# A change to a kernel

A Trainium2 kernel in raw Bass. Each change is traced through the code before it is run; then its result is given, and at the end why.

## The inputs

From the reference program:

~~~python
D_MODEL = 1024
BATCH = 1
SEQ = 256
DEPTH = 2
DEC_BATCH = 8
DEC_SEQ = 8
PAST_LEN = 2048
PAGE_SIZE = 128
MIX_WIDTH = D_MODEL
SGU_HEADS = 4
SGU_WIDTH = MIX_WIDTH // 2
SGU_HEAD_DIM = SGU_WIDTH // SGU_HEADS
CHUNK = 128
POOL_WINDOWS = (2, 4, 8, 16)
POOL_GROUPS = len(POOL_WINDOWS)
POOL_WIDTH = MIX_WIDTH - SGU_WIDTH
POOL_GROUP_DIM = POOL_WIDTH // POOL_GROUPS
POOL_BUF = max(POOL_WINDOWS) - 1
IN_WIDTH = 2 * SGU_WIDTH + POOL_WIDTH
D_FF = 7 * D_MODEL // 2
N_EXPERTS = 8
TOP_K = 2
N_DENSE = (DEPTH + 1) // 2
N_MOE = DEPTH // 2
EPS = 1e-6
kernel_name = 'hybrid_sgu_pool_adaln_decoder_step'
_drawn_inputs = setup_inputs
def setup_inputs(seed: int = 0) -> dict:
    key = jax.random.key(seed)
    ks = jax.random.split(key, 32)
    f32 = jnp.float32
    nrm = lambda k, shape, s: jax.random.normal(k, shape, f32) * s
    gain = lambda k, shape: 1.0 + nrm(k, shape, 0.02)
    return {
        'x_prompt': nrm(ks[0], (BATCH, SEQ, D_MODEL), 1.0),
        'x_sample': nrm(ks[1], (DEC_BATCH, DEC_SEQ, D_MODEL), 1.0),
        'state_pool': nrm(ks[2], (DEPTH, DEC_BATCH, POOL_BUF, POOL_WIDTH), 1.0),
        'c_prompt': nrm(ks[3], (BATCH, D_MODEL), 1.0),
        'c_sample': nrm(ks[4], (DEC_BATCH, D_MODEL), 1.0),
        'norm1_g': gain(ks[5], (DEPTH, D_MODEL)),
        'norm2_g': gain(ks[6], (DEPTH, D_MODEL)),
        'ada_w': nrm(ks[7], (DEPTH, D_MODEL, 6 * D_MODEL), 0.5 * D_MODEL ** -0.5),
        'ada_b': nrm(ks[8], (DEPTH, 6 * D_MODEL), 0.02),
        'w_in': nrm(ks[9], (DEPTH, D_MODEL, IN_WIDTH), D_MODEL ** -0.5),
        'v_norm_g': gain(ks[10], (DEPTH, SGU_WIDTH)),
        'v_norm_b': nrm(ks[11], (DEPTH, SGU_WIDTH), 0.02),
        'sgu_w': nrm(ks[12], (DEPTH, SGU_HEADS, CHUNK, CHUNK), CHUNK ** -0.5),
        'sgu_b': 1.0 + nrm(ks[13], (DEPTH, SGU_HEADS, CHUNK), 0.1),
        'pool_w': nrm(ks[14], (DEPTH, POOL_GROUPS, POOL_GROUP_DIM, POOL_GROUP_DIM), POOL_GROUP_DIM ** -0.5),
        'pool_scale': 1.0 + nrm(ks[15], (DEPTH, POOL_WIDTH), 0.1),
        'branch_a_g': gain(ks[16], (DEPTH, SGU_WIDTH)),
        'branch_b_g': gain(ks[17], (DEPTH, POOL_WIDTH)),
        'w_out': nrm(ks[18], (DEPTH, MIX_WIDTH, D_MODEL), MIX_WIDTH ** -0.5),
        'ffn_w1': nrm(ks[19], (N_DENSE, D_MODEL, D_FF), D_MODEL ** -0.5),
        'ffn_w3': nrm(ks[20], (N_DENSE, D_MODEL, D_FF), D_MODEL ** -0.5),
        'ffn_w2': nrm(ks[21], (N_DENSE, D_FF, D_MODEL), D_FF ** -0.5),
        'router_w': nrm(ks[22], (N_MOE, D_MODEL, N_EXPERTS), D_MODEL ** -0.5),
        'moe_w1': nrm(ks[23], (N_MOE, N_EXPERTS, D_MODEL, D_FF), D_MODEL ** -0.5),
        'moe_w3': nrm(ks[24], (N_MOE, N_EXPERTS, D_MODEL, D_FF), D_MODEL ** -0.5),
        'moe_w2': nrm(ks[25], (N_MOE, N_EXPERTS, D_FF, D_MODEL), D_FF ** -0.5),
        'final_g': gain(ks[26], (D_MODEL,)),
    }
def setup_inputs(seed=0):
    import zlib
    import numpy as np
    out = dict(_drawn_inputs(seed))
    spreads = {}
    factors = {'norm2_g': 3.449,
     'v_norm_g': 2.907,
     'v_norm_b': 2.82,
     'branch_a_g': 6.145,
     'branch_b_g': 6.316,
     'final_g': 2.777}
    for name, (base, spread) in spreads.items():
        noise = np.random.default_rng([zlib.crc32(name.encode()), seed]).standard_normal(out[name].shape)
        drawn = base * np.exp(spread * noise) if base else spread * noise
        out[name] = __import__('jax').numpy.asarray(drawn.astype(out[name].dtype))
    for name, factor in factors.items():
        out[name] = (out[name] * factor).astype(out[name].dtype)
    return out
~~~

## The kernel

This version passes the check below. Parts that the changes do not touch are left out, as marked.

~~~python
from contextlib import ExitStack
import numpy as np
import concourse.bass as bass
import concourse.mybir as mybir
F32 = mybir.dt.float32
F32R = mybir.dt.float32r
I32 = mybir.dt.int32
U32 = mybir.dt.uint32
ALU = mybir.AluOpType
ACT = mybir.ActivationFunctionType
AX = mybir.AxisListType
P = 128
D = 1024
KD = D // P
DEPTH = 2
NP_TOK = 256
NSEQ = 8
TS = 8
NS_TOK = NSEQ * TS
T = NP_TOK + NS_TOK
# ... lines 21 to 23 left out
ROWS = 1 + NSEQ
NMOD = 6 * KD
QROWS = 32
H = 4
# ... lines 28 to 32 left out
B = 512
KB = B // P
# ... lines 35 to 37 left out
NV = 84
R_N1, R_N2, R_ADAB, R_PS, R_AG, R_BG, R_FG = 0, 8, 16, 64, 68, 72, 76
RAW = 6
SPL = 3
EXTRA_MAX = 4
NI = E + EXTRA_MAX
AHEAD = 2
# ... lines 45 to 66 stand in the diff
for part in PARTS:
    if part[0] == "ada":
        for _ in range(part[1]):
# ... lines 70 to 77 left out
U_OF_PLAIN = [u for u, (plain, _) in enumerate(KIND) if plain]
U_OF_SPLIT = [u for u, (plain, _) in enumerate(KIND) if not plain]
U_MOE, S_MOE = len(KIND), n_split
# ... lines 81 to 87 stand in the diff
        'c_prompt': (1, D), 'c_sample': (NSEQ, D), 'norm1_g': (DEPTH, D), 'norm2_g': (DEPTH, D),
        'ada_w': (DEPTH, D, 6 * D), 'ada_b': (DEPTH, 6 * D), 'w_in': (DEPTH, D, 3 * HALF),
        'v_norm_g': (DEPTH, HALF), 'v_norm_b': (DEPTH, HALF), 'sgu_w': (DEPTH, H, P, P), 'sgu_b': (DEPTH, H, P),
        'pool_w': (DEPTH, H, P, P), 'pool_scale': (DEPTH, HALF), 'branch_a_g': (DEPTH, HALF),
        'branch_b_g': (DEPTH, HALF), 'w_out': (DEPTH, D, D), 'ffn_w1': (1, D, DFF), 'ffn_w3': (1, D, DFF),
        'ffn_w2': (1, DFF, D), 'router_w': (1, D, E), 'moe_w1': (1, E, D, DFF), 'moe_w3': (1, E, D, DFF),
        'moe_w2': (1, E, DFF, D), 'final_g': (D,),
    }
    out_shapes = [(1, NP_TOK, D), (NSEQ, TS, D), (DEPTH, 1, BUF, HALF), (DEPTH, NSEQ, BUF, HALF),
                  (DEPTH, 1, P, HALF), (DEPTH, NSEQ, TS, HALF)]
    d = {n: nc.dram_tensor(f"in_{n}", s, F32, kind="ExternalInput").ap() for n, s in shapes.items()}
    d['tok_rows'] = nc.dram_tensor("tok_rows", (T, D), F32, kind="Internal").ap()
    d['slot_rows'] = nc.dram_tensor("slot_rows", (P, NBLK), F32, kind="Internal").ap()
    d['mod_rows'] = nc.dram_tensor("mod_rows", (3, KD * ROWS, P), F32, kind="Internal").ap()
    d['item_rows'] = nc.dram_tensor("item_rows", (NI * P, D), F32, kind="Internal").ap()
# ... lines 103 to 105 left out
def write_program(nc, ctx, d, o):
    def sb(name, shape, dt=F32):
        return ctx.enter_context(nc.sbuf_tensor(name, shape, dt))
    def sem(name):
        return ctx.enter_context(nc.semaphore(name))
    vec = sb("vec", [P, DEPTH, NV])
# ... lines 112 to 114 left out
    raw = sb("raw", [P, RAW, KB, B])
# ... lines 116 to 143 left out
    sq = hf
# ... lines 145 to 147 left out
    mod = sb("mod", [P, DEPTH, NMOD, ROWS])
# ... lines 149 to 152 left out
    ones = sb("ones", [P, P])
# ... lines 154 to 228 left out
    mod_cols = [gain[:, 1, 1].rearrange("p k r -> p (k r)"),
                mod[:, 1, 3 * KD:4 * KD].rearrange("p k r -> p (k r)"),
                mod[:, 1, 5 * KD:6 * KD].rearrange("p k r -> p (k r)")]
    xrow = x[:].rearrange("p a b -> p (a b)")
    y0 = [htok[:, b, :] for b in range(NBLK)]
    y1 = [hrow[:, 0:D], hrow[:, D:2 * D], xrow[:, 0:D]]
    diag = hrow[:, 2 * D:2 * D + NBLK * P].rearrange("p (b t) -> p b t", t=P)
# ... lines 236 to 239 left out
    ps = ctx.enter_context(nc.psum_tensor("ps", [P, 8, 512], F32))
    raw_in = [sem(f"raw_in{i}") for i in range(RAW)]
    hi_ready = sem("hi_ready")
    lo_ready = sem("lo_ready")
# ... lines 244 to 256 left out
    half_in = [sem(f"half_in{i}") for i in range(RAW)]
# ... lines 258 to 265 left out
    mod_add = sem("mod_add")
    x_cp = sem("x_cp")
    x_new = sem("x_new")
# ... lines 269 to 274 stand in the diff
    sampled = sem("sampled")
    affine = sem("affine")
    hhi = sem("hhi")
# ... lines 278 to 378 left out
    def _(sp):
        def load(u, src, dst=None):
            if u >= RAW:
                plain, n = KIND[u - RAW]
                sp.wait_ge(plain_used if plain else lo_ready, n + 1)
            sp.dma_start(raw[:, u % RAW] if dst is None else dst, src).then_inc(raw_in[u % RAW], 16)
        def load_ada(g, i0, i1):
            l, part, _ = GROUPS[g]
            for i in range(i0, i1):
                u = U_OF_PLAIN[GROUP_AT[g] + i]
                if g <= FIRST_B:
                    half = [d['ada_w'][l][P * k:P * (k + 1), 0:GROUP_COLS].rearrange("p (c h n) -> p c h n", c=2, h=2)[:, :, g, :]
# ... lines 391 to 396 stand in the diff
        def load_in(l, j):
            r, c = IN_ORDER[l][j]
            load(U_OF_SPLIT[S_IN[l] + j], wblock(d['w_in'][l], r, 2 - c))
        def load_out(l, j):
            load(U_OF_SPLIT[S_OUT[l] + j], wblock(d['w_out'][l], *OUT_ORDER[j]))
        def load_first_mixer():
            load_ada(FIRST_A, 0, 4)
            load_in(0, 0)
            load_in(0, 1)
            load_ada(FIRST_B, 0, 4)
            load_in(0, 2)
            load_in(0, 3)
            load_ada(SELF_A[0], 0, 4)
            load_in(0, 4)
# ... lines 411 to 422 stand in the diff
            load_in(1, 1)
            load_ada(SELF_A[1], 6, 8)
            for j in range(2, N_IN):
                load_in(1, j)
                load_ada(SELF_B[1], 2 * j - 4, 2 * j - 2)
            for j in range(N_OUT):
                load_out(1, j)
        sp.dma_start(crow[0:1, :], d['c_prompt']).then_inc(c_in, 16)
        sp.dma_start(crow[1:ROWS, :], d['c_sample']).then_inc(c_in, 16)
        for b in range(2):
            sp.dma_start(xtok[:, b, :], d['x_prompt'][0, b * P:(b + 1) * P, :]).then_inc(x_in, 16)
        sp.dma_start(xtok[0:NS_TOK, 2, :], d['x_sample'].rearrange("b t d -> (b t) d")).then_inc(x_in, 16)
        load_first_mixer()
# ... lines 436 to 444 stand in the diff
                slot = (U_FFN + 4 + j) % RAW
                sp.dma_start(raw[:, slot], src).then_inc(raw_in[slot], 16)
        for j, src in enumerate(step_units(*w, NSTEP)):
            load(U_FFN + 4 + 6 * (NSTEP - 1) + j, src)
        load_next_mixer()
        sp.wait_ge(rows_cp, 2)
        sp.dma_start(d['mod_rows'].rearrange("j q c -> q j c"), mrow[0:KD * ROWS]).then_inc(rows_out, 16)
        sp.wait_ge(pool_mm, H * DEPTH)
        sp.wait_ge(d_done, DEPTH)
        sp.wait_ge(rows_out, 16)
        for j, (wide, narrow) in enumerate(((scale_row, scale_s), (shift_row, shift_s), (gt2p, gt2s[0:NS_TOK]))):
            by_row = d['mod_rows'][j].rearrange("(k r) c -> r k c", r=ROWS)
            sp.dma_start(wide.rearrange("p (k c) -> p k c", c=P), by_row[0].partition_broadcast(P)).then_inc(rows_in, 16)
            for b in range(NSEQ):
                sp.dma_start(narrow[b * TS:(b + 1) * TS].rearrange("p (k c) -> p k c", c=P),
                             by_row[1 + b].partition_broadcast(TS)).then_inc(rows_in, 16)
        def load_item(i, e):
            w = (d['moe_w1'][0, e], d['moe_w3'][0, e], d['moe_w2'][0, e])
            def put(j, src, s=None):
                n = i * N_FFN + (S_MOE + j - RAW + 1)
                sp.wait_ge(lo_ready, n if s is None else n + s * 6)
                slot = (U_MOE + j) % RAW
                sp.dma_start(raw[:, slot], src).then_inc(raw_in[slot], 16)
            for j, src in enumerate(step_units(*w, 0)):
                put(j, src)
            with sp.Fori(1, NSTEP) as s:
# ... lines 471 to 474 left out
        sp.wait_ge(plain_used, n_plain)
        with sp.Fori(0, E) as e:
            load_item(e, e)
        sp.wait_ge(routed, 1)
        n_items = sp.value_load(table[0:1, EXTRA_MAX:EXTRA_MAX + 1], min_val=E, max_val=E + EXTRA_MAX)
        with sp.If(n_items > E):
            with sp.Fori(E, n_items) as i:
                ex = sp.value_load(table[0:1, bass.ds(i - E, 1)], min_val=0, max_val=E - 1)
                load_item(i, ex)
            sp.nop()
        for b in range(NBLK):
            n = BLK[b]
            sp.wait_ge(y_done, b + 1)
            dst = o[0][0, b * P:(b + 1) * P, :] if b < 2 else o[1].rearrange("b t d -> (b t) d")
            sp.dma_start(dst, y1[b][0:n]).then_inc(y_stored, 16)
        sp.wait_ge(y_stored, 16 * NBLK)
        sp.wait_ge(stored, 16 * DEPTH * 3)
        sp.wait_ge(v_stored, 16 * DEPTH * 2)
    @block.gpsimd
    def _(gp):
        steps = [0]
        def step(ins):
            steps[0] += 1
            ins.then_inc(pool_step, 1)
            gp.wait_ge(pool_step, steps[0])
# ... lines 500 to 508 left out
        step(g.affine_select(out=ident[:], in_=ident[:], compare_op=ALU.not_equal, fill=1.0, base=0,
                             pattern=[[-1, P]], channel_multiplier=1))
# ... lines 511 to 535 left out
        gp.wait_ge(plain_used, GROUP_AT[FIRST_B + 1])
# ... lines 537 to 539 left out
        for l in range(DEPTH):
# ... lines 541 to 550 left out
            if l == 0:
                for j in range(DEPTH):
                    gp.dma_start(o[3][j, :, 0:BUF - TS, :], d['state_pool'][j, :, TS:BUF, :]).then_inc(stored, 16)
                gp.wait_ge(prep_cp, 5)
                step(g.affine_select(out=gw[:], in_=gw[:], compare_op=ALU.is_ge, fill=0.0, base=0,
# ... lines 556 to 561 stand in the diff
            gp.wait_ge(st_cp, l + 1)
            gp.dma_start(o[2][l, 0], pst[NS_TOK:NS_TOK + BUF]).then_inc(stored, 16)
            gp.dma_start(o[3][l, :, BUF - TS:, :], pst[0:NS_TOK]).then_inc(stored, 16)
# ... lines 565 to 573 left out
        for k in range(0, KD, 2):
            gp.wait_ge(x_new, 2 * KD // 2 + k // 2 + 1)
            g.tensor_tensor(xs_scaled[:, k:k + 2, :].rearrange("p k (b t) -> p k b t", t=TS),
                            x[:, k:k + 2, NP_TOK:T].rearrange("p k (b t) -> p k b t", t=TS),
                            gain[:, 1, 1, k:k + 2, 1:ROWS].unsqueeze(3).to_broadcast([P, 2, NSEQ, TS]),
# ... lines 579 to 630 left out
        gp.wait_ge(lo_ready, n_items * N_FFN + (S_MOE - 4))
# ... lines 632 to 636 left out
    def _(act):
        a = nc.scalar
        cur = [0]
        def hi(s, n=None):
            u = U_OF_SPLIT[s]
            act.wait_ge(raw_in[u % RAW], 16 * (u // RAW + 1))
            if s >= SPL:
                act.wait_ge(split_used, s - SPL + 1)
            a.activation(w_hi[:, s % SPL], raw[:, u % RAW], ACT.Copy).then_inc(hi_ready, 1)
        def hi_loop(u0, s0, j, t, per):
            act.wait_ge(raw_in[(u0 + j) % RAW], t * 16 + 16 * ((u0 + j) // RAW + 1))
            act.wait_ge(split_used, per + (s0 + j - SPL + 1))
            a.activation(w_hi[:, (s0 + j) % SPL], raw[:, (u0 + j) % RAW], ACT.Copy).then_inc(hi_ready, 1)
        def hi_to(s):
            while cur[0] < s:
                hi(cur[0])
                cur[0] += 1
# ... lines 654 to 661 left out
        def ada_rows(g):
            act.wait_ge(plain_used, GROUP_AT[g + 1])
            if g >= 1:
                act.wait_ge(row_tr, g)
            a.activation(modrow[:], ps[:, ROW_BANK[g], :], ACT.Copy).then_inc(row_out, 1)
        def std(n, bank, width):
            act.wait_ge(ssum, n + 1)
            a.activation(stdt[:], ps[:, bank, 0:T], ACT.Sqrt, scale=1.0 / width, bias=eps[:]).then_inc(std_ready, 1)
        def first_std():
# ... lines 671 to 680 left out
            a.activation(v_std[0:NS_TOK, 2:3], v_mv[0:NS_TOK, 2, 0:1], ACT.Sqrt, scale=1.0 / D,
                         bias=eps[0:NS_TOK]).then_inc(std_ready, 1)
        def norm_std(l, which):
            n = 2 * l + which
            for k in range(0, KD, 2):
# ... lines 686 to 691 left out
                a.activation(sq[:, k:k + 2, :], x[:, k:k + 2, :], ACT.Square).then_inc(sq_ready, 1)
            std(4 * l + 3 * which, 0, D)
        def norm_affine(l, which):
            n = 2 * l + which
            for b in range(KD // 2):
# ... lines 697 to 699 left out
                for k in (2 * b, 2 * b + 1):
                    a.activation(hf[:, k, 0:NP_TOK], hf[:, k, 0:NP_TOK], ACT.Identity,
                                 scale=gain[:, l, which, k, 0:1],
                                 bias=mod[:, l, 3 * KD * which + k, 0:1]).then_inc(affine, 1)
# ... lines 704 to 710 left out
        def mix_hi(l, k0, n_mix):
            for k in range(0, H, 2):
                act.wait_ge(mixed, n_mix + k // 2 + 1)
                a.activation(h_hi[:, k0 + k:k0 + k + 2, 0:T], hf[:, k0 + k:k0 + k + 2, :], ACT.Copy).then_inc(mixed_hi, 1)
        def yb_copy(l, gi):
            act.wait_ge(pool_mm, H * l + gi + 1)
            a.activation(yb[:, gi, :], ps[:, POOL_BANK[gi], 0:T], ACT.Copy,
                         scale=vec[:, l, R_PS + gi:R_PS + gi + 1]).then_inc(yb_done, 1)
# ... lines 719 to 732 left out
        def pool_norm(l):
            act.wait_ge(yb_done, H * (l + 1))
            for k in range(0, H, 2):
                a.activation(uT[:, k:k + 2, :], yb[:, k:k + 2, :], ACT.Square).then_inc(sq_ready, 1)
            act.wait_ge(v_var, l + 1)
            a.activation(v_std[:], v_mv[:, :, 1], ACT.Sqrt, bias=eps[:]).then_inc(v_sd, 1)
# ... lines 739 to 772 left out
        def mixer(l):
            act.wait_ge(split_used, S_IN[l] + N_IN)
            a.activation(uT[:], ps[:, 0:H, 0:T], ACT.Gelu_apprx_tanh).then_inc(u_out, 1)
            if l:
                ada_rows(SELF_B[1])
            mix_hi(l, H, 4 * l)
            hi_to(S_OUT[l] + 2)
            if l:
                act.wait_ge(rows_tr, 1)
                a.activation(s_rows[0:ROWS], ps[0:ROWS, 6, 3 * P:3 * P + E], ACT.Copy).then_inc(rows_cp, 1)
                a.activation(mrow[0:KD * ROWS], ps[0:KD * ROWS, 6, 0:3 * P].rearrange("p (j c) -> p j c", c=P),
                             ACT.Copy).then_inc(rows_cp, 1)
            if l == 0:
                ada_rows(SELF_B[0])
            hi_to(S_OUT[l] + 3)
            act.wait_ge(ya_done, l + 1)
            for k in range(0, H, 2):
                a.activation(sq[:, k:k + 2, :], uT[:, k:k + 2, :], ACT.Square).then_inc(sq_ready, 1)
            std(4 * l + 2, 0, HALF)
            mix_hi(l, 0, 4 * l + 2)
            hi_to(S_OUT[l] + N_OUT)
            if l == 0:
                hi_to(S_FFN + 1)
# ... lines 796 to 799 left out
        ada_rows(FIRST_A)
        hi_to(S_IN[0] + 1)
        first_hi(0)
        hi_to(S_IN[0] + 3)
        ada_rows(FIRST_B)
# ... lines 805 to 811 left out
            a.activation(silu_t[:], ps[:, 0:KB, 0:T], ACT.Silu).then_inc(f_silu, 1)
        def ffn_hi(used, mul, out=g_hi):
            act.wait_ge(split_used, used)
# ... lines 815 to 820 stand in the diff
        hi_to(s0 + 6)
        ffn_hi(s0 + 4, 1)
        act.dma_start(rw[:], d['router_w'][0].rearrange("(k p) e -> p k e", p=P)).then_inc(rw_in, 16)
        u1, s1 = U_FFN + 4, S_FFN + 4
# ... lines 825 to 834 left out
        hi_to(cur[0] + 2)
        act.wait_ge(f_lo, 6)
        ffn_silu(s1 + 32)
        hi_to(cur[0] + 3)
        ffn_hi(s1 + 34, 7, h_hi)
        hi_to(cur[0] + 1)
# ... lines 841 to 853 left out
        a.activation(tok_sb[:], tok_ss[:, 0, :], ACT.Identity, scale=1.0 / D, bias=eps[:]).then_inc(tok_sq, 1)
        for b in range(NBLK):
            tok_square(b, 1)
        for b in range(NBLK):
            n = BLK[b]
            act.wait_ge(tok_sq, NBLK + 2 + b)
            a.activation(tok_sd[0:n, b:b + 1], tok_ss[0:n, 1, b:b + 1], ACT.Sqrt, scale=1.0 / D,
                         bias=tok_sb[0:n, b:b + 1]).then_inc(tok_std, 1)
# ... lines 862 to 872 left out
        for b in range(NBLK):
# ... lines 874 to 877 left out
            a.activation(x_tok[0:n, b, HALF:D], ps[0:n, 4 + b, :], ACT.Copy).then_inc(xtok_cp, 1)
# ... lines 879 to 887 left out
        def e_item(i, last):
            def e_up(j, s=None):
                k = i * N_FFN if s is None else i * N_FFN + s * 6
                turn = i * (N_FFN // RAW) if s is None else i * (N_FFN // RAW) + s
                hi_loop(U_MOE, S_MOE, j, turn, k)
            def e_silu_step(s):
                act.wait_ge(split_used, i * N_FFN + (S_MOE + 2) if s is None else i * N_FFN + s * 6 + (S_MOE - 2 + 2))
                act.wait_ge(e_mu, i * NSTEP + 1 if s is None else i * NSTEP + s + 1)
# ... lines 896 to 911 left out
            act.wait_ge(split_used, i * N_FFN + (S_MOE + N_FFN - 4))
            if last:
                gt_split(i * NSTEP + NSTEP, gt2_hi)
                e_up(N_FFN - 1)
                for c in range(2):
                    act.wait_ge(split_used, i * N_FFN + (S_MOE + N_FFN - 1 + c))
# ... lines 918 to 924 left out
            act.wait_ge(split_used, i * N_FFN + (S_MOE + N_FFN - 1))
            act.wait_ge(y_free, i + 1)
            a.activation(e_y[:, 0:B], ps[:, 3, :], ACT.Copy)
            act.wait_ge(split_used, i * N_FFN + (S_MOE + N_FFN))
            a.activation(e_y[:, B:D], ps[:, 4, :], ACT.Copy).then_inc(y_cp, 1)
# ... lines 930 to 937 left out
        def y_norm(b):
# ... lines 939 to 942 left out
            a.activation(y_sd[0:n, b:b + 1], y_ss[0:n, b:b + 1], ACT.Sqrt, scale=1.0 / D,
                         bias=eps[0:n]).then_inc(y_std, 1)
# ... lines 945 to 947 left out
    def _(ve):
# ... lines 949 to 951 left out
        def step(ins):
            steps[0] += 1
            ins.then_inc(dve, 1)
            ve.wait_ge(dve, steps[0])
        def lo(s):
            u = U_OF_SPLIT[s]
            ve.wait_ge(hi_ready, s + 1)
            v.tensor_tensor(w_lo[:, s % SPL], raw[:, u % RAW], w_hi[:, s % SPL].bitcast(F32),
                            ALU.subtract).then_inc(lo_ready, 1)
        def lo_loop(u0, s0, j, per):
            ve.wait_ge(hi_ready, per + (s0 + j + 1))
            v.tensor_tensor(w_lo[:, (s0 + j) % SPL], raw[:, (u0 + j) % RAW], w_hi[:, (s0 + j) % SPL].bitcast(F32),
                            ALU.subtract).then_inc(lo_ready, 1)
# ... lines 965 to 975 left out
        v.tensor_copy(cT[:, :, 0:ROWS],
                      ps[:, 0, 0:KD * ROWS].rearrange("p (k r) -> p k r", r=ROWS)).then_inc(prep_cp, 1)
# ... lines 978 to 988 left out
        v.tensor_copy(vec[:], ps[:, 1, 0:DEPTH * NV].rearrange("p (l n) -> p l n", n=NV)).then_inc(prep_cp, 1)
# ... lines 990 to 997 left out
            v.tensor_copy(gw[:, 1], ps[:, 5, :].rearrange("p (h t) -> p h t", t=P)).then_inc(prep_cp, 1)
        def ada_add(g):
            ve.wait_ge(row_tr, g + 1)
# ... lines 1001 to 1006 stand in the diff
                                biases.rearrange("p (j m) -> p j m", m=4).unsqueeze(3).to_broadcast([P, 4, 4, ROWS]),
                                ALU.add).then_inc(mod_add, 1)
                return
            rows = ps[:, TURN_BANK[g], :].rearrange("p (m q c r) -> p q c m r", m=4, q=2, c=2)
            out = mod[:, l, chunks, :].rearrange("p (c h m) r -> p h c m r", c=2, h=2)[:, g]
            bias = biases.rearrange("p (c h m) -> p h c m", c=2, h=2)[:, g]
            step(v.tensor_tensor(out, rows[:, 0, :, :, 0:ROWS], bias.unsqueeze(3).to_broadcast([P, 2, 4, ROWS]), ALU.add))
            v.tensor_tensor(out, out, rows[:, 1, :, :, 0:ROWS], ALU.add).then_inc(mod_add, 1)
        def first_gain(half):
            ve.wait_ge(mod_add, half + 1)
            k = 4 * half
            step(v.scalar_tensor_tensor(out=gain[:, 0, 0, k:k + 4], in0=mod[:, 0, KD + k:KD + k + 4, :], scalar=1.0,
                                        in1=vec[:, 0, R_N1 + k:R_N1 + k + 4].unsqueeze(2).to_broadcast([P, 4, ROWS]),
                                        op0=ALU.add, op1=ALU.mult))
        def ada_gain(l, which):
            ve.wait_ge(mod_add, (SELF_B[l] if which else NEXT) + 1)
            r = (R_N1, R_N2)[which]
            c = (3 * which + 1) * KD
            step(v.scalar_tensor_tensor(out=gain[:, l, which], in0=mod[:, l, c:c + KD, :], scalar=1.0,
                                        in1=vec[:, l, r:r + KD].unsqueeze(2).to_broadcast([P, KD, ROWS]),
# ... lines 1027 to 1030 left out
        def norm_scale(n, k):
            v.tensor_tensor(hf[:, k:k + 2, :], x[:, k:k + 2, :],
                            rstd[:].unsqueeze(1).to_broadcast([P, 2, T]), ALU.mult).then_inc(scaled, 1)
            ve.wait_ge(scaled, 4 * n + k // 2 + 1)
        def norm(l, which):
# ... lines 1036 to 1038 left out
            def scale_pair(b):
# ... lines 1040 to 1043 left out
                gn = gain[:, l, which, k:k + 2, 1:ROWS].unsqueeze(3).to_broadcast([P, 2, NSEQ, TS])
# ... lines 1045 to 1158 left out
        def branch_lo(k0, n_mix):
            for k in range(0, H, 2):
                ve.wait_ge(mixed_hi, n_mix + k // 2 + 1)
                v.tensor_tensor(h_lo[:, k0 + k:k0 + k + 2, 0:T], hf[:, k0 + k:k0 + k + 2, :],
                                h_hi[:, k0 + k:k0 + k + 2, 0:T].bitcast(F32), ALU.subtract).then_inc(h_ready, 1)
        def mixer(l):
# ... lines 1165 to 1181 left out
            v.tensor_tensor(uT[:], uT[:], gated, ALU.mult).then_inc(ya_done, 1)
# ... lines 1183 to 1219 left out
        def project_out(l):
            s = S_OUT[l]
            lo_to(s + 4)
            for c in range(2):
                if l == 0:
                    lo_to(S_FFN + 1 + c)
# ... lines 1226 to 1235 left out
        ve.wait_ge(ssum, 1)
        for k in range(0, KD, 2):
            step(v.tensor_tensor(hf[:, k:k + 2, :], x[:, k:k + 2, :],
                                 ps[:, 0, 0:T].unsqueeze(1).to_broadcast([P, 2, T]), ALU.mult))
# ... lines 1240 to 1252 left out
        def ffn_add(c, used, own):
            ve.wait_ge(split_used, used)
            ve.wait_ge(f_add, own)
            half = facc[:, 4 * c:4 * c + 4, :]
# ... lines 1257 to 1262 stand in the diff
        lo_to(s0 + 6)
        ffn_mul(s0 + 4, 1)
        ffn_lo(1)
# ... lines 1266 to 1340 left out
        v.tensor_tensor(upto[:, 2:, :], upto[:, 1:2, :].to_broadcast([P, 2, E]),
                        chosen[:, 1:2, :].to_broadcast([P, 2, E]), ALU.add).then_inc(chosen_r, 1)
# ... lines 1343 to 1348 left out
        step(v.scalar_tensor_tensor(out=own0[:], in0=rank[:, :, 0], scalar=1.0, in1=chosen[:, :, 0],
                                    op0=ALU.add, op1=ALU.mult))
# ... lines 1351 to 1419 left out
        def e_item(i, last, first=False):
            def e_lo_unit(j, s=None):
                lo_loop(U_MOE, S_MOE, j, i * N_FFN if s is None else i * N_FFN + s * 6)
            def e_mul(s):
                if s is None:
                    ve.wait_ge(split_used, i * N_FFN + (S_MOE + 4))
                    ve.wait_ge(e_si, i * NSTEP + 1)
                else:
                    ve.wait_ge(split_used, i * N_FFN + s * 6 + (S_MOE - 2 + 4))
# ... lines 1429 to 1513 left out
    def _(pe):
        t_ = nc.tensor
# ... lines 1516 to 1519 left out
        def warm(n):
            for _ in range(n):
                t_.matmul(ps[:, 7, 0:P], ones[:], ones[:], start=True, stop=True)
# ... lines 1523 to 1525 left out
        for k in range(KD):
            ins = t_.transpose(ps[:, 0, k * ROWS:(k + 1) * ROWS], cs_row[:, k * P:(k + 1) * P], ident[0:ROWS, 0:ROWS])
        ins.then_inc(prep_tr, 1)
        def ada(g, i0, i1):
            n_units = GROUPS[g][2]
            for i in range(i0, i1):
                if i == 0 and g > FIRST_B:
                    pe.wait_ge(row_out, g)
                u = U_OF_PLAIN[GROUP_AT[g] + i]
                pe.wait_ge(raw_in[u % RAW], 16 * (u // RAW + 1))
# ... lines 1536 to 1542 stand in the diff
        def ada_tr(g):
            pe.wait_ge(row_out, g + 1)
            if g >= 1:
                pe.wait_ge(mod_add, g)
# ... lines 1547 to 1559 stand in the diff
                pe.wait_ge(x_cp, k - 1)
            for b in range(NBLK):
                n = BLK[b]
                ins = t_.transpose(ps[:, 2 + k % 2, b * P:b * P + n], xtok[0:n, b, k * P:(k + 1) * P], ident[0:n, 0:n])
            ins.then_inc(prep_tr, 1)
        pe.wait_ge(prep_cp, 1)
        ada(FIRST_A, 0, 2)
# ... lines 1567 to 1571 left out
        for b in range(NBLK):
            n = BLK[b]
            ins = t_.matmul(ps[:, 0, b * P:b * P + n], ones[0:n, :], diag[0:n, b, 0:n], start=True, stop=True)
        ins.then_inc(ssum, 1)
        ada(FIRST_A, 2, 4)
        pe.wait_ge(prep_cp, 2)
        ada_tr(FIRST_A)
        warm(8)
        def buffer_tr(l):
            if l == 0:
                pe.wait_ge(buf_in, 16)
                pe.wait_ge(mod_add, FIRST_B + 1)
# ... lines 1584 to 1600 left out
        def unit(s):
            pe.wait_ge(lo_ready, s + 1)
# ... lines 1603 to 1628 left out
        def project_in_first():
# ... lines 1630 to 1636 left out
            pe.wait_ge(lo_ready, s + 1)
# ... lines 1638 to 1640 left out
            for k in range(KB):
                if k == 1:
                    ada(FIRST_B, 3, 4)
                if k == 2:
                    ada_tr(FIRST_B)
# ... lines 1646 to 1651 left out
            pe.wait_ge(lo_ready, s + 3)
# ... lines 1653 to 1655 left out
            for k in range(KB):
                if k == 1:
                    buffer_tr(1)
                if k == 2:
                    pe.wait_ge(prep_cp, 4)
                    ada(SELF_A[0], 0, 2)
                ins = in_products(0, 3, w, k)
            ins.then_inc(split_used, 1)
            ada(SELF_A[0], 2, 4)
# ... lines 1665 to 1669 left out
            ada(SELF_A[0], 4, 6)
# ... lines 1671 to 1675 left out
            ada(SELF_A[0], 6, 8)
            w = unit(s + 4)
            pe.wait_ge(st_cp, 1)
            pe.wait_ge(yb_done, H)
            for k in range(KB):
                ins = in_products(0, 4, w, k)
# ... lines 1682 to 1689 stand in the diff
            ins.then_inc(split_used, 1)
        def by_pairs(n, w, bank0):
            wh, wl = w
            for b in range(KB // 2):
                for wt, ht, ready in ((wh, h_hi, hhi), (wh, h_lo, None), (wl, h_hi, None)):
                    if ready is None:
# ... lines 1696 to 1698 left out
                    for k in (2 * b, 2 * b + 1):
                        for m in range(4):
                            ins = t_.matmul(ps[:, bank0 + m, 0:T], wt[:, k, m * P:(m + 1) * P], ht[:, k, 0:T],
                                            start=(k == 0 and ready is not None), stop=False)
            ins.then_inc(split_used, 1)
        def by_parts(s, turn):
            wh, wl = w_hi[:, s % SPL], w_lo[:, s % SPL]
            pe.wait_ge(hi_ready, s + 1)
            for q, (wt, ht) in enumerate(((wh, h_hi), (wh, h_lo), (wl, h_hi))):
                if q == 2:
                    pe.wait_ge(lo_ready, s + 1)
                for k in range(KB):
# ... lines 1711 to 1714 left out
                    if q == 1 and k == 2:
                        ada_tr(turn)
# ... lines 1717 to 1720 left out
        def project_in_next():
            s = S_IN[1]
            by_pairs(2, unit(s), 0)
            ada(SELF_A[1], 6, 8)
            by_parts(s + 1, SELF_A[1])
            for j in range(2, N_IN):
                if j == 3 or j == 5:
                    ada(SELF_B[1], 2 * j - 6, 2 * j - 4)
                if j == 2:
                    pe.wait_ge(mod_add, SELF_A[1] + 1)
# ... lines 1731 to 1736 left out
                if j == 4:
# ... lines 1738 to 1740 left out
                    mix_pool(1, 3)
                    ada(SELF_B[1], 2, 4)
                    pe.wait_ge(st_cp, 2)
# ... lines 1744 to 1750 stand in the diff
                ins.then_inc(split_used, 1)
        def state_rows(l):
            for gi in range(H):
# ... lines 1754 to 1767 left out
        def mod_rows():
            pe.wait_ge(gain_ready, 1)
            for j in range(3):
                t_.transpose(ps[0:KD * ROWS, 6, j * P:(j + 1) * P], mod_cols[j], ident[:])
            for k in range(KD):
                ins = t_.matmul(ps[0:ROWS, 6, 3 * P:3 * P + E], mod[:, 1, 3 * KD + k, :], rw[:, k, :], start=(k == 0),
# ... lines 1774 to 1780 stand in the diff
            for h in range(H):
                mix_gate(l, h)
                if l and h == 0:
# ... lines 1784 to 1791 stand in the diff
                                ident[:])
        def sample_logits(k0, k1):
            for k in range(k0, k1):
# ... lines 1795 to 1797 left out
        def block_logits(b, k0, k1):
            for k in range(k0, k1):
# ... lines 1800 to 1802 left out
        def logits(k0, k1):
            block_logits(0, k0, k1)
            sample_logits(k0, k1)
            return block_logits(1, k0, k1)
        def first_rows(part):
# ... lines 1808 to 1813 left out
            elif part == NBLK:
                block_logits(0, 0, KB)
            elif part == NBLK + 1:
                sample_logits(0, KB)
            elif part == NBLK + 2:
                block_logits(1, 0, KB)
        def project_out(l):
            s = S_OUT[l]
            if l:
                pe.wait_ge(mod_add, SELF_B[1] + 1)
                pe.wait_ge(rows_cp, 2)
            else:
                pe.wait_ge(mod_add, SELF_A[0] + 1)
                pe.wait_ge(row_out, SELF_B[0] + 1)
            for q, (r, c) in enumerate(OUT_ORDER):
                wh, wl = unit(s + q)
                if q == 1:
                    pe.wait_ge(std_ready, 4 * l + 3)
                    pe.wait_ge(mod_add, SELF_B[l] + 1)
# ... lines 1833 to 1840 left out
                if q < N_OUT - 1:
                    for k in range(KB):
                        if q == 0 and k == 3:
                            pe.wait_ge(ya_done, l + 1)
                            if l == 0:
                                ada_tr(SELF_B[0])
                            sum_squares(12 * l + 2, 0, H, 0)
# ... lines 1848 to 1858 left out
        project_in_first()
        mixer(0)
        project_out(0)
# ... lines 1862 to 1872 stand in the diff
                for m in range(4):
                    mc = slice(m * P, (m + 1) * P)
                    out = ps[:, bank0 + m, 0:T]
# ... lines 1876 to 1888 left out
        def ffn_unit(j, per):
            pe.wait_ge(lo_ready, per + (S_FFN + 4 + j + 1))
            sl = (S_FFN + 4 + j) % SPL
            return w_hi[:, sl], w_lo[:, sl]
        for j in range(4):
# ... lines 1894 to 1900 stand in the diff
            up(*unit(S_FFN + j), j % 2, 4 * (j // 2), j < 2, NEXT if j == 1 else None)
        def ffn_down(s):
            pe.wait_ge(f_lo, s)
# ... lines 1904 to 1920 left out
        down(*unit(S_FFN + 40), 0, h_hi, h_lo)
        pe.wait_ge(f_add, 14)
        wh, wl = unit(S_FFN + 41)
# ... lines 1924 to 1933 left out
        sum_squares(8, 0, KD, 0)
        ada(SELF_A[1], 0, 6)
# ... lines 1936 to 1963 left out
        t_.matmul(ranks[:, 3 * E:4 * E], ones[last, :], chosen[last, 2, :], start=False, stop=True).then_inc(rank_mm, 1)
# ... lines 1965 to 1988 left out
        def e_item(i, first=False):
            def e_unit(j, s=None):
                k = i * N_FFN if s is None else i * N_FFN + s * 6
                pe.wait_ge(lo_ready, k + (S_MOE + j + 1))
# ... lines 1993 to 2071 left out
~~~

## The check

Each version is built for the chip and then run in the instruction-level simulator with its race detector on. The run must end, and the outputs must be finite and agree with the reference within bounds. A version can fail by a data race, a semaphore race, a deadlock, NaN or inf, wrong values, a read of memory that it has not written, or a refusal by the build. The simulator fills memory that was never written with NaN and refuses most reads of bytes that still belong to an earlier tile.

## Change 1, to the kernel above

~~~diff
--- before.py
+++ after.py
@@ -45,22 +45,23 @@
 PAD = 4
 N_IN, N_OUT, N_FFN = 6, 4, 6 * NSTEP
 GROUP_COLS = 4 * B
-GROUPS = [(0, 0, 4), (0, 0, 4), (0, 1, 8), (0, 2, 8), (1, 0, 8), (1, 1, 8), (1, 2, 8)]
+GROUPS = [(0, 0, 4), (0, 0, 4), (0, 1, 8), (0, 2, 4), (0, 2, 4), (1, 0, 8), (1, 1, 8), (1, 2, 8)]
 GROUP_AT = [sum(n for _, _, n in GROUPS[:g]) for g in range(len(GROUPS) + 1)]
 FIRST_A, FIRST_B = 0, 1
-SELF_A, SELF_B = [2, 5], [3, 6]
-NEXT = 4
+SELF_A, SELF_B = [2, 6], [3, 7]
+GATE2, NEXT = 4, 5
+CHUNK = {SELF_B[0]: 4, GATE2: 5}
 IN_ORDER = [[(0, 0), (0, 1), (1, 0), (1, 1), (0, 2), (1, 2)], [(0, 0), (1, 0), (0, 1), (1, 1), (0, 2), (1, 2)]]
 FIRST_MIXER = [("ada", 4), ("in", 0, 2), ("ada", 4), ("in", 0, 2), ("ada", 4), ("in", 0, 1), ("ada", 4), ("in", 0, 1),
-               ("ada", 4), ("out", 0, 1), ("ada", 2), ("out", 0, 1), ("ada", 2), ("out", 0, 2)]
+               ("ada", 4), ("out", 0, N_OUT)]
 NEXT_MIXER = [("in", 1, 1), ("ada", 6), ("in", 1, 1), ("ada", 2)] + [("in", 1, 1), ("ada", 2)] * 4 + [("out", 1, N_OUT)]
-PARTS = FIRST_MIXER + [("ffn", 0, 2), ("ada", 8), ("ffn", 0, N_FFN - 2)] + NEXT_MIXER
+PARTS = FIRST_MIXER + [("ffn", 0, 2), ("ada", 10), ("ffn", 0, 1), ("ada", 2), ("ffn", 0, N_FFN - 3)] + NEXT_MIXER
 OUT_ORDER = [(1, 1), (1, 0), (0, 0), (0, 1)]
 POOL_BANK = [1, 2, 3, 2]
 LAST_BANK = [(0, 1), (6, 7), (2, 5)]
 XS_BANK, XS_BANK0, LOGIT_BANK, RANK_BANK, IDX_BANK = (6, 7), (3, 7), 3, 7, 5
-ROW_BANK = [6, 7, 7, 7, 7, 7, 7]
-TURN_BANK = [5, 7, 5, 1, 5, 5, 5]
+ROW_BANK = [6, 7, 7, 7, 6, 7, 7, 7]
+TURN_BANK = [5, 7, 5, 1, 4, 5, 5, 5]
 KIND = []
 START, START_S = {}, {}
 n_plain = n_split = 0
@@ -81,7 +82,7 @@
 S_IN = [START_S["in", l] for l in range(DEPTH)]
 S_OUT = [START_S["out", l] for l in range(DEPTH)]
 S_FFN = START_S["ffn", 0]
-U_FFN = U_OF_SPLIT[S_FFN + 2] - 2
+U_FFN = U_OF_SPLIT[S_FFN + 4] - 4
 def build_program(nc):
     shapes = {
         'x_prompt': (1, NP_TOK, D), 'x_sample': (NSEQ, TS, D), 'state_pool': (DEPTH, NSEQ, BUF, HALF),
@@ -269,6 +270,7 @@
     row_sq = sem("row_sq")
     diag_ready = sem("diag_ready")
     sq_ready = sem("sq_ready")
+    sq_paired = sem("sq_paired")
     ssum = sem("ssum")
     std_ready = sem("std_ready")
     scaled = sem("scaled")
@@ -391,6 +393,9 @@
                             for k in (2 * i, 2 * i + 1)]
                     load(u, half[0], raw[:, u % RAW, 0:2])
                     sp.dma_start(raw[:, u % RAW, 2:4], half[1]).then_inc(half_in[u % RAW], 16)
+                elif g in CHUNK:
+                    load(u, d['ada_w'][l][2 * P * i:2 * P * (i + 1), D * CHUNK[g]:D * (CHUNK[g] + 1)].rearrange(
+                        "(q p) n -> p q n", p=P), raw[:, u % RAW].rearrange("p (q c) n -> p q (c n)", q=2))
                 else:
                     load(u, d['ada_w'][l][P * i:P * (i + 1), GROUP_COLS * part:GROUP_COLS * (part + 1)],
                          raw[:, u % RAW].rearrange("p k n -> p (k n)"))
@@ -411,12 +416,8 @@
             load_ada(SELF_A[0], 4, 8)
             load_in(0, 5)
             load_ada(SELF_B[0], 0, 4)
-            load_out(0, 0)
-            load_ada(SELF_B[0], 4, 6)
-            load_out(0, 1)
-            load_ada(SELF_B[0], 6, 8)
-            load_out(0, 2)
-            load_out(0, 3)
+            for j in range(N_OUT):
+                load_out(0, j)
         def load_next_mixer():
             load_in(1, 0)
             load_ada(SELF_A[1], 0, 6)
@@ -436,9 +437,13 @@
         w = (d['ffn_w1'][0], d['ffn_w3'][0], d['ffn_w2'][0])
         for j, src in enumerate(step_units(*w, 0)):
             if j == 2:
-                load_ada(NEXT, 0, 8)
+                load_ada(GATE2, 0, 4)
+                load_ada(NEXT, 0, 6)
+            if j == 3:
+                load_ada(NEXT, 6, 8)
             load(U_OF_SPLIT[S_FFN + j], src)
         sp.wait_ge(plain_used, GROUP_AT[NEXT + 1])
+        sp.wait_ge(lo_ready, S_FFN + 3)
         with sp.Fori(1, NSTEP) as s:
             for j, src in enumerate(dyn_units(*w, s)):
                 sp.wait_ge(lo_ready, s * 6 + (S_FFN + 4 - 6 + j - RAW + 1))
@@ -556,6 +561,9 @@
                                      pattern=[[0, DEPTH * H], [1, P]], channel_multiplier=-1))
                 g.affine_select(out=gs[:], in_=gs[:], compare_op=ALU.is_ge, fill=0.0, base=P - NS_TOK,
                                 pattern=[[0, DEPTH * H], [1, NS_TOK]], channel_multiplier=-1).then_inc(masked, 1)
+            for k in range(0, H, 2):
+                gp.wait_ge(sq_ready, 12 * l + k // 2 + 1)
+                g.tensor_tensor(uT[:, k, :], uT[:, k, :], uT[:, k + 1, :], ALU.add).then_inc(sq_paired, 1)
             gp.wait_ge(v_done, l + 1)
             gp.dma_start(o[4][l, 0], v_norm[:, 1, :]).then_inc(v_stored, 16)
             gp.dma_start(o[5][l].rearrange("b t c -> (b t) c"), v_norm[NS_TOK:P, 2, :]).then_inc(v_stored, 16)
@@ -815,6 +823,8 @@
             act.wait_ge(f_mul, mul)
             a.activation(out[:, 0:KB, :], g_f[:], ACT.Copy).then_inc(f_hi, 1)
         s0 = S_FFN
+        ada_rows(GATE2)
+        hi_to(s0 + 3)
         ada_rows(NEXT)
         hi_to(s0 + 4)
         ffn_silu(s0 + 2)
@@ -1001,6 +1011,13 @@
             l, part, _ = GROUPS[g]
             chunks = slice(2 * KD * part, 2 * KD * (part + 1))
             biases = vec[:, l, R_ADAB + 2 * KD * part:R_ADAB + 2 * KD * (part + 1)]
+            if g in CHUNK:
+                rows = ps[:, TURN_BANK[g], :].rearrange("p (m q h r) -> p q h m r", m=4, q=2, h=2)[:, :, :, :, 0:ROWS]
+                out = mod[:, l, KD * CHUNK[g]:KD * (CHUNK[g] + 1), :].rearrange("p (h m) r -> p h m r", h=2)
+                bias = vec[:, l, R_ADAB + KD * CHUNK[g]:R_ADAB + KD * (CHUNK[g] + 1)].rearrange("p (h m) -> p h m", h=2)
+                step(v.tensor_tensor(out, rows[:, 0], bias.unsqueeze(3).to_broadcast([P, 2, 4, ROWS]), ALU.add))
+                v.tensor_tensor(out, out, rows[:, 1], ALU.add).then_inc(mod_add, 1)
+                return
             if g > FIRST_B:
                 rows = ps[:, TURN_BANK[g], :].rearrange("p (m j r) -> p j m r", m=4, j=4)[:, :, :, 0:ROWS]
                 v.tensor_tensor(mod[:, l, chunks, :].rearrange("p (j m) r -> p j m r", m=4), rows,
@@ -1257,6 +1274,7 @@
             v.tensor_tensor(half, half, ps[:, 4 * c:4 * c + 4, 0:T], ALU.add).then_inc(f_add, 1)
         s0, s1, u1 = S_FFN, S_FFN + 4, U_FFN + 4
         v.memset(facc[:], 0.0).then_inc(f_add, 2)
+        ada_add(GATE2)
         lo_to(s0 + 3)
         ada_add(NEXT)
         ada_gain(1, 0)
@@ -1536,7 +1554,7 @@
                 if g <= FIRST_B:
                     pe.wait_ge(half_in[u % RAW], 16 * (u // RAW + 1))
                 for j in range(4):
-                    k = 2 * i + j // 2 if g <= FIRST_B else i
+                    k = 2 * i + j // 2 if n_units == 4 else i
                     ins = t_.matmul(ps[QROWS * j:QROWS * (j + 1), ROW_BANK[g], :], cT[:, k, :], raw[:, u % RAW, j, :],
                                     start=(i == 0), stop=(i == n_units - 1))
                 ins.then_inc(plain_used, 1)
@@ -1547,13 +1565,18 @@
             for m in range(4):
                 ins = t_.transpose(ps[:, TURN_BANK[g], m * P:(m + 1) * P], modrow[:, m * P:(m + 1) * P], ident[:])
             ins.then_inc(row_tr, 1)
-        def sum_squares(n_sq, k0, k1, bank, of=sq):
+        def sum_squares(n_sq, k0, k1, bank):
             for k in range(k0, k1):
                 if k % 2 == 0:
                     pe.wait_ge(sq_ready, n_sq + (k - k0) // 2 + 1)
-                ins = t_.matmul(ps[:, bank, 0:T], ones[:], of[:, k, :], start=(k == k0), stop=(k == k1 - 1))
+                ins = t_.matmul(ps[:, bank, 0:T], ones[:], sq[:, k, :], start=(k == k0), stop=(k == k1 - 1))
             ins.then_inc(ssum, 1)
         warm(10)
+        def sum_pairs(n, bank):
+            for k in range(0, H, 2):
+                pe.wait_ge(sq_paired, n + k // 2 + 1)
+                ins = t_.matmul(ps[:, bank, 0:T], ones[:], uT[:, k, :], start=(k == 0), stop=(k == H - 2))
+            ins.then_inc(ssum, 1)
         pe.wait_ge(x_in, 16 * N_X)
         for k in range(KD):
             if k >= 2:
@@ -1682,8 +1705,8 @@
             ins.then_inc(split_used, 1)
             pe.wait_ge(prep_cp, 5)
             ada_tr(SELF_A[0])
-            ada(SELF_B[0], 0, 4)
-            sum_squares(0, 0, H, 4, uT)
+            ada(SELF_B[0], 0, 2)
+            sum_pairs(0, 4)
             w = unit(s + 5)
             for k in range(KB):
                 ins = in_products(0, 5, w, k)
@@ -1744,7 +1767,7 @@
                     pe.wait_ge(yb_done, 2 * H)
                 if j == 5:
                     pe.wait_ge(v_out, 2)
-                    sum_squares(12, 0, H, 4, uT)
+                    sum_pairs(2, 4)
                 w = unit(s + j)
                 for k in range(KB):
                     ins = in_products(1, j, w, k)
@@ -1774,7 +1797,7 @@
                                 stop=(k == KD - 1))
             ins.then_inc(rows_tr, 1)
         def mixer(l):
-            ada(SELF_B[l], 6 if l else 4, 8 if l else 6)
+            ada(SELF_B[l], 6 if l else 2, 8 if l else 4)
             pe.wait_ge(masked, 1)
             pe.wait_ge(v_done, l + 1)
             pe.wait_ge(u_out, l + 1)
@@ -1784,8 +1807,6 @@
                     ada_tr(SELF_B[1])
                 if l and h == H - 2:
                     mod_rows()
-                if l == 0 and h == 0:
-                    ada(SELF_B[0], 6, 8)
         def x_transpose(b, k):
             n = BLK[b]
             return t_.transpose(ps[0:n, 4 * (k // KB) + b, (k % KB) * P:(k % KB + 1) * P], x[:, k, b * P:b * P + n],
@@ -1862,11 +1883,14 @@
         pe.wait_ge(x_new, 2)
         sum_squares(4, 0, KD, 0)
         pe.wait_ge(x_new, 4)
-        ada(NEXT, 0, 6)
+        ada(GATE2, 0, 4)
+        ada(NEXT, 0, 2)
         def up(wh, wl, r, bank0, fresh=False, turn=None):
             for k in range(KB):
                 kk = r * KB + k
-                if turn is not None and k == 2:
+                if turn is not None and k == 1:
+                    ada(turn, 6, 8)
+                if turn is not None and k == 3:
                     ada_tr(turn)
                 if fresh:
                     pe.wait_ge(h_ready, 8 + kk // 2 + 1)
@@ -1894,7 +1918,8 @@
             if j == 2:
                 pe.wait_ge(mod_add, NEXT + 1)
             if j == 1:
-                ada(NEXT, 6, 8)
+                ada_tr(GATE2)
+                ada(NEXT, 2, 6)
             if j == 0:
                 by_pairs(1, unit(S_FFN), 0)
                 continue
~~~

### Trace

1. Hunks in order.
- Constants: group 3 splits into `SELF_B[0]`=3 and `GATE2`=4, 4 units each. `NEXT`=5, `SELF_A[1]`=6, `SELF_B[1]`=7. `CHUNK`, `PARTS`, `ROW_BANK`, `TURN_BANK` change.
- `U_FFN` is taken from split unit `S_FFN + 4`.
- New semaphore `sq_paired`.
- SP: two-row-block loads for `g in CHUNK`; the order of `out`, `GATE2`, `NEXT` and ffn loads; an added wait `lo_ready, S_FFN + 3`.
- Pool: two in-place adds on `uT` per layer.
- ACT: `ada_rows(GATE2)`, `hi_to(s0 + 3)`.
- DVE: a branch of `ada_add` for `CHUNK`; `ada_add(GATE2)`.
- PE: `k` by `n_units`; `sum_pairs` on bank 4; trip ranges of `ada`; positions of `ada`/`ada_tr` around the ffn.

2. Unit numbering. First mixer: ada 0-3, in 4-5, ada 6-9, in 10-11, ada 12-15, in 16, ada 17-20, in 21, ada 22-25, out 26-29. Then ffn0, ffn1 at 30, 31; GATE2 32-35; NEXT0-5 at 36-41; ffn2 at 42; NEXT6-7 at 43-44; ffn3 at 45; ffn4 at 46. SP issues `load_ada(GATE2, 0, 4)`, `load_ada(NEXT, 0, 6)`, ffn2, `load_ada(NEXT, 6, 8)`, ffn3: the same sequence. `U_FFN` = 46-4 = 42. Total ada units are 20+12+16 = 48, the sum of `GROUPS` (4+4+8+4+4+8+8+8). `U_FFN + j` does not give ffn0, ffn1 or ffn2, but its printed uses are `U_FFN + 4` onward, and the static loads of ffn0 to ffn3 use `U_OF_SPLIT`.

3. Contents of a new unit. The load takes rows 256i..256i+255 and 1024 columns, `"(q p) n -> p q n"`, shape [128,2,1024]; the destination [128,4,512] viewed as [128,2,1024] matches. Slice j is q=j//2, column half j%2. PE uses `k = 2 * i + j // 2 if n_units == 4 else i`, so k=2i+q: i=0 gives 0,0,1,1 and i=3 gives 6,6,7,7. All eight contraction blocks are used. SELF_A and NEXT have 8 units and keep k=i. `half_in` is awaited only for g<=1, where it is incremented.

4. The turn. Partition 32j+r of `modrow` lands at free m*128+32j+r, so `(m q h r)` with r=32 is right. The output index h*4+m is column h*512+m*128. Both operands are [P,2,4,9]; the first add has one PSUM input plus a broadcast SBUF bias, the second `out` plus one PSUM input. `step` waits between them, closing the same-engine read-after-write that the Trainium skill warns about for VectorE. Chunk 4 goes to `ada_gain(0, 1)`, c=(3+1)*KD, which waits `mod_add` 4: SELF_B[0] is the fourth increment. Chunk 5 is the ffn gate; `ada_gain(1, 0)` later makes DVE wait `mod_add` 6, past GATE2's fifth.

5. First-mixer loads and PE. PE does `ada(SELF_B[0], 0, 2)` (22, 23), needing in4's lo and unit 17 used; both precede. In `mixer(0)` it does 2,4 (24, 25), needing 18 and 19. Out units 26-29 need 20, in5's lo, 22 and 23; ffn0 and ffn1 need 24 and 25. All uses come earlier on PE or DVE than what they release. `ada_rows(SELF_B[0])` waits 20 plain uses, reached there. The removed `ada(SELF_B[0], 6, 8)` leaves no unit unused.

6. The Pool adds. Does `12 * l + k // 2 + 1` name the right squares? ACT per layer: pool_norm 2, mixer 2, norm2 4, next norm 4. So layer 0 uses 1,2 and layer 1 uses 13,14, agreeing with the removed `sum_squares(0, ...)` and `sum_squares(12, ...)`. `sum_pairs` waits `sq_paired` 1,2 then 3,4; the matmuls on k=0,2 read sums of 0+1 and 2+3, start on the first, stop on the second. ssum still rises once. Operands are SBUF only, legal for GpSimd, and each core touches only its own partitions.

7. Who overwrites `uT` next? ACT's Gelu waits `split_used, S_IN[l] + N_IN`. PE runs `sum_pairs` before in5's products, whose increment comes at the end of the stream; the Trainium skill's TensorE page says matmuls complete in program order. So Pool→`sq_paired`→PE→`split_used`→ACT orders both Pool accesses and PE reads.

8. Can Pool be stuck before the adds? At l=0 it waits `prep_cp` 5, which PE itself awaits before `ada_tr(SELF_A[0])`, before `sum_pairs`. Its previous-layer tail needs `v_done` 1 and `st_cp` 1, both before layer 1. Lines 541-550 and 565-573 are left out; no printed wait there closes a cycle.

9. PE at the ffn entrance. `ada(GATE2, 0, 4)` waits `row_out` 4, already required by `project_out(0)`. Its loads 32-35 need out units' lo at 26-29. `ada(NEXT, 0, 2)` now waits `row_out` 5, which is ACT's `ada_rows(GATE2)` placed after norm2's ACT work. Does that work need PE beyond this point? It needs `ssum` from `sum_squares(4, 0, KD, 0)`, issued earlier, and DVE's scaling. `ada_rows(GATE2)` needs 24 plain uses and `row_tr` 4, both met. The new `hi_to(s0 + 3)` follows it, so ffn2's load (needing unit 36 used) is not awaited too early by any printed line. Units 36 and 37 need ffn0's and ffn1's lo; DVE makes them in `project_out`, via `lo_to(S_FFN + 1 + c)`.

10. The middle. After ffn0, PE does `ada_tr(GATE2)`: `row_out` 5, `mod_add` 4, met. `ada(NEXT, 2, 6)` uses 38-41, needing 32-35. In `up` for j=1, k=1, `ada(NEXT, 6, 8)` uses 43, 44, needing 37, 38; SP reaches them after 42 (needs 36). ACT's hi of ffn2 (split 12) needs `split_used` 10, true after `project_out`. Then `ada_rows(NEXT)` sees 32 uses and `row_tr` 5. At k=3 `ada_tr(NEXT)` needs `row_out` 6 and `mod_add` 5; DVE's `ada_add(GATE2)` gives 5 before `lo_to(s0 + 3)`. j=2 waits `mod_add` 6, given by `ada_add(NEXT)`. No cycle.

11. Banks. GATE2 sums in 6, turns in 4; NEXT sums in 7, turns in 5; ffn j<2 writes 0-3, so the open group in 7 shares no bank. Banks 4-7 are rewritten at j=2, after `mod_add` 6, which implies the row copies and turn reads. Entry to bank 6 follows `x_new` 4, after project_out's residual updates. `modrow` reuse is held by `row_tr, g`.

12. Slots entering the loop. At s=1 predecessors are 40, 41, 42, 43, 44, 45. The formula for j=2 gives only `lo_ready` S_FFN+1, while ffn2 needs S_FFN+3; the added wait supplies that. j=5 gives S_FFN+4, right for ffn3. The NEXT units are covered by `plain_used, GROUP_AT[NEXT + 1]`. At s=2, S_FFN+5+j is exact.

13. Weighing: no fault found. The riskiest access is the dynamic load over ffn2's slot, closed by `sp.wait_ge(lo_ready, S_FFN + 3)`; next is PE's earlier dependence on `row_out` 5, closed by ACT's order as printed. Hidden ACT lines leave some doubt. The forecast is a pass.

Verdict before the run: it passes the check (chance of passing: 84 in 100).

### Result

The version passed the check. It also gave the right result on a Trainium2 chip.

## Why change 1 passed

A near version failed with a data race:

~~~text
RaceCondition: Single-core race (core 0)
WRITE(raw) without proper synchronization with prior op READ(raw) which is DVE instruction #184, but this WRITE is only synchronized with DVE instructions through #179. The current op is SDMA packets on HWDGE queue of SP (qSPDynamicHW) engines 0,1,2,3,4,5,6,7,8,9,10,11,12,13,14,15 (#61 on engine 0).
Prior Instruction I-1907 : DVE TensorTensor wait:S[hi_ready]>=13 out=[dt.float32r@w_lo_set:[[6144, 128], [1, 2048]]] in=[dt.float32@raw_set:[[12288, 128], [1, 2048]], dt.float32@w_hi_set:[[6144, 128], [1, 2048]]] op=AluOpType.subtract  update:S[lo_ready]++1
[cut]
~~~

From that version to this one:

~~~diff
--- before.py
+++ after.py
@@ -444,4 +444,5 @@
             load(U_OF_SPLIT[S_FFN + j], src)
         sp.wait_ge(plain_used, GROUP_AT[NEXT + 1])
+        sp.wait_ge(lo_ready, S_FFN + 3)
         with sp.Fori(1, NSTEP) as s:
             for j, src in enumerate(dyn_units(*w, s)):
~~~

The riskiest place is the raw ring at loop entry. In the dynamic load at s=1, j=2 the slot is (46+2)%6=0, the slot of ffn2 (unit 42). The loop's own wait there gives 6+(10+4-6+2-6+1)=11, while DVE's last read of ffn2 raises `lo_ready` to 13. `plain_used` at `GROUP_AT[NEXT + 1]`=32 does not imply that read: PE finishes NEXT before it uses ffn2. `sp.wait_ge(lo_ready, S_FFN + 3)` is the 13 that closes it.

The near version lacks exactly that line. Its message names a DVE subtract waiting `hi_ready`>=13, which is split 12, ffn2, as the prior read of `raw`, and an SP HWDGE write ordered only with earlier DVE work. SP's strongest earlier `lo_ready` wait was 12, for unit 37 (unit 36 waited for 11).

Before the change, ffn2 and ffn3 were adjacent and ffn2 was overwritten at j=4, where the same formula gives 13. Placing two ada units between them moved ffn2 to j=2, outside the formula's reach.

The deciding rule, from the code and the message, is that a refill must wait for the slot's last reader. The `uT` pairing is closed by `sq_paired` and then `split_used`.

The trace in hindsight. Step 12 decided it: it computed 11 against the needed 13 at j=2 and named the added wait, which the near version's message confirms. Step 8 rested on left-out Pool lines, step 9 partly on left-out ACT lines ahead of the ffn, and step 11 on the left-out part of `project_out` for banks 4 and 6. The pass settles these for the simulator, and the chip run gave the right result.

To carry over. When a change interleaves units differently in a shared load ring, recompute for each slot at a loop's first trip which unit it held and whether the loop's linear wait formula reaches that unit's last reader.
